# A change to a kernel

A Trainium2 kernel in raw Bass. Each change is traced through the code before it is run; then its result is given, and at the end why.

## The inputs

From the reference program:

~~~python
D_MODEL = 1024
BATCH = 1
SEQ = 256
DEPTH = 2
CHUNK = 64
N_META = 16
SB_HEADS = 8
SB_HEAD_DIM = 64
SB_WIDTH = SB_HEADS * SB_HEAD_DIM
CONV_CH = D_MODEL // 2
CONV_K = 31
D_FF = 2816
Q_BLOCK = 128
NORM_EPS = 1e-6
LN_EPS = 1e-5
IN_SIZES = [SB_WIDTH, SB_WIDTH, SB_WIDTH, CONV_CH, CONV_CH, D_MODEL, D_MODEL]
IN_SPLITS = [int(s) for s in np.cumsum(IN_SIZES)[:-1]]
IN_WIDTH = int(sum(IN_SIZES))
N_MIXERS = 4
RMS_EPS = 1e-6
D_FF_2 = ((8 * D_MODEL // 3 + 255) // 256) * 256
DA_HEAD_DIM = 64
DA_HEADS = D_MODEL // (2 * DA_HEAD_DIM)
DA_QBLOCK = 128
RT_HEADS = 4
RT_KEY_DIM = D_MODEL // RT_HEADS
RT_VAL_DIM = 2 * RT_KEY_DIM
RT_CHUNK = 128
SG_WIDTH = 3 * D_MODEL
SG_GROUPS = 8
SG_CHUNK = 128
LRU_WIDTH = ((4 * D_MODEL // 3 + 255) // 256) * 256
LRU_BLOCK = 128
LRU_BLOCKS = LRU_WIDTH // LRU_BLOCK
CONV_WIDTH = 4
RG_C = 8.0
_drawn_inputs = setup_inputs
def setup_inputs(seed=0):
    out = dict(first_inputs(seed))
    for name, value in second_inputs(seed + 1).items():
        if name != "x":
            out[name + "_2"] = value
    return out
def setup_inputs(seed=0):
    import zlib
    import numpy as np
    out = dict(_drawn_inputs(seed))
    spreads = {}
    factors = {'ffn1_norm_2': 3.791,
     'ffn2_norm_2': 5.923,
     'da_q_gain_2': 4.668,
     'da_k_gain_2': 5.247,
     'da_subln_2': 10.688,
     'rt_subln_2': 58.0}
    for name, (base, spread) in spreads.items():
        noise = np.random.default_rng([zlib.crc32(name.encode()), seed]).standard_normal(out[name].shape)
        drawn = base * np.exp(spread * noise) if base else spread * noise
        out[name] = __import__('jax').numpy.asarray(drawn.astype(out[name].dtype))
    for name, factor in factors.items():
        out[name] = (out[name] * factor).astype(out[name].dtype)
    return out
~~~

## The kernel

This version passes the check below. Parts that the changes do not touch are left out, as marked.

~~~python
import math
from contextlib import ExitStack
import numpy as np
import concourse.bass as bass
from concourse import mybir
D = 1024
KD = D // 128
META = 16
SEQ = 256
T = META + SEQ
FF = 2816
FT = FF // 128
# ... lines 13 to 15 left out
RING = 4
CONV_K = 31
CH = 4
SB_HEADS = 8
# ... lines 20 to 35 left out
def bases():
    out, p, p8, p11, a, f = [], 0, 0, 0, 0, 0
    for kind in PHASES:
        out.append(dict(P=p, P8=p8, P11=p11, A=a, F=f))
        for count, cols in STREAM[kind]:
            p += count
            if cols == K8:
                p8 += count
            else:
                p11 += count
        a += ACCS[kind]
        f += FT if kind == "ffn" else 0
    return out, p, p8, p11
BASE, PANELS, PANELS8, PANELS11 = bases()
COLS = [c for kind in PHASES for count, c in STREAM[kind] for _ in range(count)]
LN_EXP, SILU = "natural_log_exp_and_others", "silu_and_others"
def first_col(y):
    return 0 if y <= LAST_MIX else META
def u_base(y):
# ... lines 55 to 73 stand in the diff
    ALU = mybir.AluOpType
    ACT = mybir.ActivationFunctionType
    AX = mybir.AxisListType
    ctx = ExitStack()
    with ctx:
        def sb(name, shape, dt=f32, where=None):
            return (where or ctx).enter_context(nc.sbuf_tensor(name, shape, dt))
        def sem(name):
            return ctx.enter_context(nc.semaphore(name))
# ... lines 83 to 88 left out
        sq = sb("sq", [128, T])
        ssq = sb("ssq", [128, T])
        R = sb("R", [128, T])
        epsilons = sb("epsilons", [128, 3])
        rms_eps, ln_eps, one = (epsilons[:, i:i + 1] for i in range(3))
        consts = sb("consts", [128, CONSTS, 128])
        mean_d, mean_512, mean_128, mean_64, ident, ones_f, tri_f = (consts[:, i, :] for i in range(7))
        ones_r = sb("ones_r", [128, 128], f32r)
        tri_r = sb("tri_r", [128, 128], f32r)
        ident_r = sb("ident_r", [128, 128], f32r)
        mask_r = sb("mask_r", [128, 2, 128], f32r)
        gain = sb("gain", [128, len(PHASES), KD])
        both_gains = sb("both_gains", [128, KD])
        sgain = sb("sgain", [128, 2 * CH * (CONV_K + 3) + 3 + 16])
        lam_in = sb("lam_in", [128, 4, 64])
        lam_p = sb("lam_p", [128, 2, 64])
        lam2 = sb("lam2", [128, 5])
        C0 = 2 * CH * (CONV_K + 3)
        def conv_w(l, c, k):
            return sgain[:, (l * CH + c) * (CONV_K + 3) + k:(l * CH + c) * (CONV_K + 3) + k + 1]
# ... lines 109 to 121 left out
        with ExitStack() as area:
            proj = sb("proj", [128, 36, T], f32, area)
            cpad = sb("cpad", [128, CH, CPAD + T], f32, area)
            qk = sb("qk", [128, 16, T], f32r, area)
            v_hi = sb("v_hi", [128, 3, 512], f32r, area)
            v_lo = sb("v_lo", [128, 3, 512], f32r, area)
            ez = sb("ez", [128, SW], f32, area)
            nlk = sb("nlk", [128, SW], f32, area)
            ex = sb("ex", [128, SW], f32, area)
            lk_hi = sb("lk_hi", [128, SW], f32r, area)
            lk_lo = sb("lk_lo", [128, SW], f32r, area)
            at_hi = sb("at_hi", [128, 2, SW], f32r, area)
            at_lo = sb("at_lo", [128, 2, SW], f32r, area)
            ao_hi = sb("ao_hi", [128, 4, T], f32r, area)
            ao_lo = sb("ao_lo", [128, 4, T], f32r, area)
            tprod = sb("tprod", [128, TAP_RING, T], f32, area)
        with ExitStack() as area:
            dist = sb("dist", [128, 384], f32, area)
            dqk = sb("dqk", [128, 2, 2, SEQ], f32, area)
            dsq = sb("dsq", [128, 2, SEQ], f32, area)
            drq = sb("drq", [128, 2, SEQ], f32, area)
            dn = sb("dn", [128, 2, SEQ], f32, area)
            dn_hi = sb("dn_hi", [128, 2, SEQ], f32r, area)
# ... lines 145 to 181 left out
        bank = [ctx.enter_context(nc.psum_tensor(f"bank{i}", [128, 512], f32)) for i in range(8)]
        NORM = bank[7]
        raw_loaded = [sem(f"raw_loaded{i}") for i in range(RING)]
        hi_ready, lo_ready, panel_used = sem("hi_ready"), sem("lo_ready"), sem("panel_used")
        a_evac = sem("a_evac")
        h_done, u_hi_ready, u_ready = sem("h_done"), sem("u_hi_ready"), sem("u_ready")
        sq_done, ssq_done = sem("sq_done"), sem("ssq_done")
        norm_full, log_done, R_ready, eps_set = (sem(s) for s in ("norm_full", "log_done", "R_ready", "eps_set"))
        gains_joined, R_joined = sem("gains_joined"), sem("R_joined")
        silu_done, prod_done = sem("silu_done"), sem("prod_done")
        hid_hi_ready, hid_ready = sem("hid_hi_ready"), sem("hid_ready")
        gain_loaded, const_loaded, const_r = (sem(s) for s in ("gain_loaded", "const_loaded", "const_r"))
        x_loaded = [sem(f"x_loaded{i}") for i in range(2)]
        lam_step, lam_exp, table_loaded, stored = (sem(s) for s in ("lam_step", "lam_exp", "table_loaded", "stored"))
        pad_done, b_gate, cin_done, tap_done, tap_product, pool_tap_done = (
# ... lines 197 to 202 stand in the diff
            sem(s) for s in ("r2_log", "d_ro_log", "d_rq_log", "r_ro_log"))
        qk_hi_ready, qk_ready, vt_full, v_hi_ready, v_ready = (
            sem(s) for s in ("qk_hi_ready", "qk_ready", "vt_full", "v_hi_ready", "v_ready"))
        z_full, az_done, e_done, l_done, nlk_done = (
            sem(s) for s in ("z_full", "az_done", "e_done", "l_done", "nlk_done"))
        lk_hi_ready, lk_ready, c_full = (sem(s) for s in ("lk_hi_ready", "lk_ready", "c_full"))
        at_hi_ready, at_ready = (sem(s) for s in ("at_hi_ready", "at_ready"))
        o_full, ao_hi_ready, ao_ready = (sem(s) for s in ("o_full", "ao_hi_ready", "ao_ready"))
        d_sq_done, d_qksum, d_rq_done, d_n_done, d_n_hi, d_n_ready = (
            sem(s) for s in ("d_sq_done", "d_qksum", "d_rq_done", "d_n_done", "d_n_hi", "d_n_ready"))
        d_vt_full, d_v_hi, d_v_ready, d_s_full, d_sc_done, d_max_done = (
            sem(s) for s in ("d_vt_full", "d_v_hi", "d_v_ready", "d_s_full", "d_sc_done", "d_max_done"))
        d_nmax, d_exps, d_rec, d_c1, d_t1, d_a_done = (
            sem(s) for s in ("d_nmax", "d_exps", "d_rec", "d_c1", "d_t1", "d_a_done"))
# ... lines 217 to 229 left out
        def width(y):
            return T - first_col(y)
# ... lines 232 to 236 left out
        def act_split(act, n, it=0):
            if not isinstance(it, int) or n < PANELS:
                act.wait_ge(raw_loaded[n % RING], 16 * (n // RING + 1) + 16 * it)
                if n >= RING:
                    act.wait_ge(panel_used, n - RING + 1 + RING * it)
                act.activation(whi[:, n % RING, 0:COLS[n]], raw[:, n % RING, 0:COLS[n]],
                               ACT.Copy).then_inc(hi_ready, 1)
# ... lines 244 to 250 left out
        def act_update(act, y, f):
# ... lines 252 to 256 left out
            act.activation(u_hi[:, f, win(y)], h[:, f, win(y)], ACT.Copy,
                           scale=norm_gain(y, f)).then_inc(u_hi_ready, 1)
# ... lines 259 to 301 left out
        def act_rsqrt(act, out, src, eps, log_done, count, done):
            act.activation(out, src, ACT.Ln, bias=eps).then_inc(log_done, 1)
            act.wait_ge(log_done, count)
            act.activation(out, out, ACT.Exp, scale=-0.5).then_inc(done, 1)
# ... lines 306 to 344 left out
        def _(pe):
            def ffn(y):
                b, N, W = BASE[y], width(y), win(y)
                slow = y == 0
                def gate_up(it, norm=False):
                    for j in range(RING):
# ... lines 351 to 354 left out
                        for k in range(KD):
# ... lines 356 to 359 left out
                            mm = products(pe, bank[g % 4][:, 0:N], n % RING, k, u_hi[:, k, W],
# ... lines 361 to 373 left out
            def out_proj(y, n0, per_tile, tiles, x, ready, count, N, lag=3):
                group = RING // per_tile
                with pe.Fori(0, KD // group) as it:
                    for j in range(group):
                        pe.wait_ge(h_done, KD * (y + 1) + j - 1 + group * it)
                        for q in range(per_tile):
                            n = n0 + per_tile * j + q
                            pe.wait_ge(lo_ready, n + 1 + RING * it)
                            for k in range(tiles):
                                K, last = q * tiles + k, per_tile * tiles - 1
                                if j == 0 and (K == 0 or K > last - lag):
                                    pe.wait_ge(ready, count - (lag if K == 0 else last - K))
                                mm = products(pe, bank[4 + j % 2][:, 0:N], n % RING, k, *x(K),
                                              K == 0, K == last)
                            mm.then_inc(panel_used, 1)
            def mix(y, l):
                b = BASE[y]
                P, A = b["P"], b["A"]
                W2, N2 = win(y + 1), width(y + 1)
                flat = qk[:, :, :].rearrange("p a t -> p (a t)")
                def in_panel(j, cols=T):
                    pe.wait_ge(lo_ready, P + j + 1)
                    pe.wait_ge(a_evac, A + j - MIX_BANKS + 1)
                    for k in range(KD):
                        if j == 0 and k in (0, KD - 2, KD - 1):
                            pe.wait_ge(u_ready, u_base(y) + (KD - 2 if k == 0 else k + 1))
                        mm = products(pe, bank[j % MIX_BANKS][:, 0:cols], (P + j) % RING, k, u_hi[:, k, T - cols:T],
# ... lines 401 to 410 stand in the diff
                    z = bank[6 + hd % 2]
                    for i, (s0, c0, w) in enumerate(S_TILES):
                        for n, (kt, qt) in enumerate(((0, 8), (0, 12), (4, 8))):
                            ks, qs = (kt + f) * T + s0, (qt + f) * T + s0
                            pe.matmul(z[:, c0:c0 + w], flat[rows, ks:ks + 128], flat[rows, qs:qs + w],
                                      start=(i == 0 and n == 0), stop=False, skip_group_check=True)
                    (_, a0, _), (_, a1, _), (_, a2, last) = S_TILES
                    whole = z[:, :]
                    two = bass.AP(whole.tensor, whole.offset + a0, [whole.ap[0], [a1 - a0, 2], [1, 128]])
                    pe.matmul(two, ident_r[:, :], mask_r[:, :, :], start=False, stop=False, skip_group_check=True)
                    pe.matmul(z[:, a2:a2 + last], ident_r[:, :], mask_r[:, 0, 0:last], start=False, stop=True,
                              skip_group_check=True).then_inc(z_full, 1)
                def transpose_v():
# ... lines 424 to 430 stand in the diff
                        mm.then_inc(vt_full, 1)
                def suffix_sums(hd):
                    pe.wait_ge(lk_ready, SB_HEADS * l + hd + 1)
                    for n, lk in enumerate((lk_hi, lk_lo)):
                        for i, (s0, c0, w) in enumerate(S_TILES):
                            for i2, (s2, c2, w2) in enumerate(S_TILES[i:]):
                                at = c0 + s2 - s0
                                mm = pe.matmul(bank[6 + hd % 2][:, at:at + w2], (ones_r if i2 else tri_r)[:, :],
                                               lk[:, c2:c2 + w2], start=False, stop=(n == 1), skip_group_check=True)
# ... lines 440 to 445 stand in the diff
                    for i, (s0, c0, w) in enumerate(S_TILES):
                        for n, (vv, at) in enumerate(((v_hi, at_hi), (v_hi, at_lo), (v_lo, at_hi))):
                            mm = pe.matmul(bank[5][:, s0:T], vv[:, i, cols], at[:, hd % 2, c0:c0 + w],
# ... lines 449 to 480 stand in the diff
                    for p in range(4):
                        n = P + 36 + 4 * part + p
                        pe.wait_ge(lo_ready, n + 1)
                        if p == 0:
                            if part == 1:
                                pe.wait_ge(ao_ready, SB_HEADS * (l + 1))
                        for ff in range(2):
                            g = 36 + 8 * part + 2 * p + ff
                            pe.wait_ge(a_evac, A + g - MIX_BANKS + 1)
                            for k in range(4):
                                if part == 0 and p == 0 and ff == 0:
                                    pe.wait_ge(co_ready, CH * l + k + 1)
                                x_hi, x_lo = ((qk[:, k, W2], qk[:, KD + k, W2]),
                                              (ao_hi[:, k, W2], ao_lo[:, k, W2]))[part]
                                mm = products(pe, bank[g % MIX_BANKS][:, 0:N2], n % RING, 4 * ff + k, x_hi,
# ... lines 496 to 499 left out
            def in_panel2(y, j):
# ... lines 501 to 503 left out
                for k in range(KD):
                    if j == 0 and k in (0, KD - 2, KD - 1):
                        pe.wait_ge(u_ready, u_base(y) + (KD - 2 if k == 0 else k + 1))
                    mm = products(pe, bank[panel_bank(j)][:, 0:SEQ], (b["P"] + j) % RING, k, u_hi[:, k, META:T],
                                  u_lo[:, k, META:T], k == 0, k == KD - 1)
                mm.then_inc(panel_used, 1)
            def da(y):
                b = BASE[y]
                def out_tiles(f0, f1, k0, k1):
# ... lines 513 to 515 left out
                    for f in range(f0, f1):
# ... lines 517 to 519 left out
                        for k in range(k0, k1):
                            first = f % 2 == 0 and k == 0
                            w_h, w_l = (w[:, n % RING, k * 128:k * 128 + 128] for w in (whi, wlo))
                            for i, (w, x) in enumerate(((w_h, dy_hi), (w_h, dy_lo), (w_l, dy_hi))):
                                mm = pe.matmul(bank[f // 2][:, SEQ * (f % 2):SEQ * (f % 2) + SEQ], w, x[:, k, :],
                                               start=(first and i == 0), stop=(k == KD - 1 and i == 2),
                                               skip_group_check=True)
# ... lines 527 to 667 left out
        def _(act):
# ... lines 669 to 714 left out
            def mix(y, l):
                b = BASE[y]
                P, A, H = b["P"], b["A"], SB_HEADS * l
                W2, N2 = win(y + 1), width(y + 1)
                act_norm(act, y)
                f0, taps, first = T - N2, len(POOL_CONV) * CONV_K, len(POOL_CONV)
                state = {"tap": first}
                def tap_products(count):
                    for i in range(state["tap"], min(state["tap"] + count, taps)):
                        c, k = pool_tap(i)
                        if i < 2 * first:
                            act.wait_ge(cin_done, CH * l + c + 1)
                        m = i - first
                        if m >= TAP_RING:
                            act.wait_ge(pool_tap_done, taps * l + i - TAP_RING + 1)
                        elif l > 0:
                            act.wait_ge(pool_tap_done, taps * l)
# ... lines 732 to 752 stand in the diff
                def co_hi(c):
                    act.wait_ge(ysilu, CH * l + c + 1)
                    act.activation(qk[:, c, W2], proj[:, A_SLOT + c, W2], ACT.Copy).then_inc(co_hi_ready, 1)
                for t in range(SB_HEADS + 3):
                    if t < SB_HEADS:
                        act.wait_ge(z_full, H + t + 1)
                        if t >= 1:
                            act.wait_ge(nlk_done, H + t)
                        act.activation(ez[:, :], bank[6 + t % 2][:, 0:SW], ACT.Abs).then_inc(az_done, 1)
                        act.wait_ge(az_done, H + t + 1)
                        act.activation(ez[:, :], ez[:, :], ACT.Exp, scale=-1.0).then_inc(e_done, 1)
                        act.wait_ge(e_done, H + t + 1)
                        act.activation(ez[:, :], ez[:, :], ACT.Ln, bias=one).then_inc(l_done, 1)
                    if t >= 3:
                        hd = t - 3
                        rows = slice(64 * (hd % 2), 64 * (hd % 2) + 64)
# ... lines 769 to 795 stand in the diff
                        if hd >= 1:
                            act.wait_ge(at_ready, H + hd)
                        act.activation(ex[:, :], bank[6 + hd % 2][:, 0:SW], ACT.Exp)
# ... lines 799 to 819 stand in the diff
                    for f in (2 * p, 2 * p + 1):
                        act.wait_ge(m_done, KD * l + f + 1)
                        act.activation(qk[:, f, W2], proj[:, G_SLOT + f, W2], ACT.Copy).then_inc(m_hi_ready, 1)
                act_split(act, P + 43 + RING)
                out_proj(y, P + 44, 1)
            def da(y):
                b = BASE[y]
                P, A = b["P"], b["A"]
                act_norm(act, y)
                def normed_hi(hd):
                    act.wait_ge(d_on_done, hd + 1)
                    act.activation(dy_hi[:, hd, :], don[:, :], ACT.Copy).then_inc(d_y_hi, 1)
                for t in range(DA_HEADS + 3):
                    if 2 <= t <= DA_HEADS + 1:
                        act.wait_ge(d_nmax, t - 1)
                        for i, (c0, w) in enumerate(((0, 128), (128, 256))):
                            for m in range(2):
                                j = 2 * i + m
                                act.activation(dp[:, m, c0:c0 + w], dsc[:, m, c0:c0 + w], ACT.Exp,
                                               bias=dst[:, 4 + j:5 + j], accum_out=dst[:, 8 + j:9 + j])\
# ... lines 840 to 871 left out
            def rt(y):
                b = BASE[y]
                P, A = b["P"], b["A"]
# ... lines 875 to 938 left out
        def _(dve):
# ... lines 940 to 954 left out
            def out_proj(y, n0, per_tile, factor, N, sources=None):
                W = win(y if N == width(y) else y + 1)
# ... lines 957 to 969 left out
            def ffn(y):
# ... lines 971 to 989 left out
                with dve.Fori(0, FT // 2 - 1) as it:
                    for p in range(2):
                        tile(b["P"] + 2 * p, b["A"] + 2 * p, b["F"] + p, 2 * it + p, p, it, False)
                for p in range(2):
                    f = FT - 2 + p
                    tile(b["P"] + 2 * f, b["A"] + 2 * f, b["F"] + f, f, p, 0, True)
                out_proj(y, b["P"] + 2 * FT, 2, 0.5, N)
            def mix(y, l):
                b = BASE[y]
                P, A, H = b["P"], b["A"], SB_HEADS * l
                W2, N2 = win(y + 1), width(y + 1)
                cacc = proj[:, A_SLOT:A_SLOT + CH, :]
                state = {"tap": 0}
                def read_out(j):
# ... lines 1004 to 1010 stand in the diff
                        dve.tensor_tensor(dst, src, R[:, T - cols:T], ALU.mult).then_inc(a_evac, 1)
                    dve_split(dve, P + j + RING)
                def taps(count):
                    total, f0 = len(DVE_CONV) * CONV_K, T - N2
                    for i in range(state["tap"], min(state["tap"] + count, total)):
                        c, k = DVE_CONV[i % len(DVE_CONV)], i // len(DVE_CONV)
                        acc = bank[TAP_BANK + i % len(DVE_CONV)][:, 0:N2]
                        if k == 0:
                            dve.wait_ge(cin_done, CH * l + c + 1)
                            dve.tensor_scalar(acc, cpad[:, c, f0:T], conv_w(l, c, 0),
                                              conv_w(l, c, CONV_K), ALU.mult, ALU.add).then_inc(tap_done, 1)
                        else:
                            dve.wait_ge(tap_done, total * l + i - len(DVE_CONV) + 1)
                            dve.scalar_tensor_tensor(out=acc if k < CONV_K - 1 else cacc[:, c, W2],
                                                     in0=cpad[:, c, f0 + k:k + T], scalar=conv_w(l, c, k), in1=acc,
                                                     op0=ALU.mult, op1=ALU.add).then_inc(tap_done, 1)
                        state["tap"] = i + 1
                if l == 0:
                    dve.wait_ge(const_loaded, CONST_LOADS * 16)
                    dve.tensor_copy(ones_r[:, :], ones_f).then_inc(const_r, 1)
                    dve.tensor_copy(tri_r[:, :], tri_f).then_inc(const_r, 1)
# ... lines 1032 to 1060 stand in the diff
                        hd = t - 3
                        rows = slice(64 * (hd % 2), 64 * (hd % 2) + 64)
# ... lines 1063 to 1079 stand in the diff
                            dve.wait_ge(lk_ready, H + t)
# ... lines 1081 to 1087 stand in the diff
                        dve.wait_ge(pool_tap_done, len(POOL_CONV) * CONV_K * (l + 1))
# ... lines 1089 to 1115 stand in the diff
                    for f in (2 * p, 2 * p + 1):
                        m = proj[:, G_SLOT + f, W2]
                        dve.wait_ge(a_evac, A + 44 + f + 1)
                        dve.tensor_tensor(m, m, proj[:, G_SLOT + KD + f, W2], ALU.add).then_inc(m_done, 1)
                    if p < 3:
                        dve_split(dve, P + 40 + p + RING)
                    for f in (2 * p, 2 * p + 1):
                        dve.wait_ge(m_hi_ready, KD * l + f + 1)
                        dve.tensor_tensor(qk[:, KD + f, W2], proj[:, G_SLOT + f, W2], qk[:, f, W2],
                                          ALU.subtract).then_inc(m_ready, 1)
                dve_split(dve, P + 43 + RING)
                out_proj(y, P + 44, 1, 1.0, N2)
            def da(y):
                b = BASE[y]
                P, A, W = b["P"], b["A"], win(y)
# ... lines 1131 to 1133 left out
                def read_out(j, dst):
                    dve.wait_ge(panel_used, P + j + 1)
                    dve.tensor_tensor(dst, bank[j % 2][:, 0:SEQ], R[:, W], ALU.mult).then_inc(a_evac, 1)
                    dve_split(dve, P + j + RING)
# ... lines 1138 to 1209 left out
            def rt(y):
                b = BASE[y]
                P, A, W = b["P"], b["A"], win(y)
# ... lines 1213 to 1301 left out
        def _(pool):
# ... lines 1303 to 1308 left out
            for y, kind in enumerate(PHASES):
# ... lines 1310 to 1314 left out
                if kind == "mix":
                    l, W2 = layer, win(y + 1)
# ... lines 1317 to 1319 left out
                    def taps(count):
                        total, first = len(POOL_CONV) * CONV_K, len(POOL_CONV)
                        for i in range(state["tap"], min(state["tap"] + count, total)):
                            c, k = pool_tap(i)
                            acc = proj[:, A_SLOT + c, W2]
                            if k == 0:
                                pool.wait_ge(cin_done, CH * l + c + 1)
                                pool.tensor_scalar(acc, cpad[:, c, T - width(y + 1):T], conv_w(l, c, 0),
                                                   conv_w(l, c, CONV_K), ALU.mult, ALU.add).then_inc(pool_tap_done, 1)
                            else:
                                pool.wait_ge(tap_product, (total - first) * l + i - first + 1)
                                pool.wait_ge(pool_tap_done, total * l + i - first + 1)
                                pool.tensor_tensor(acc, acc, tprod[:, (i - first) % TAP_RING, W2], ALU.add)\
                                    .then_inc(pool_tap_done, 1)
                            state["tap"] = i + 1
                    taps(len(POOL_CONV) * CONV_K)
                    pool.wait_ge(pool_tap_done, len(POOL_CONV) * CONV_K * (l + 1))
                    pool.wait_ge(tap_done, len(DVE_CONV) * CONV_K * (l + 1))
                    for c in range(1, CH):
                        if c > 1:
# ... lines 1340 to 1345 stand in the diff
SMALLS = 2 * CH * (CONV_K + 3) + 3 + 16
CONST_LOADS = 3
CONSTS = 9
def tables():
    p = np.arange(128)[:, None]
    c = np.arange(128)[None, :]
    one = np.ones((128, 128))
    parts = [one / D, one / 512, one / 128, (p // 64 == c // 64) / 64.0, p == c, -one, -1.0 * (p >= c)]
    far = 1e30
    parts += 2 * [np.where(c > p, 0.0, -far)]
    for d in (p - c, 128 + p - np.arange(256)[None, :],
              np.arange(256)[None, :] - p, c - p):
        parts.append(np.where(d >= 0, d, far))
    return np.ascontiguousarray(np.concatenate([np.asarray(x, np.float64) for x in parts], 1), np.float32)
def kernel(**inputs):
    import numpy as _np
    import concourse.bacc as _bacc
# ... lines 1363 to 1365 left out
    def panels(w, tiles):
        K, F = w.shape
        parts = K // 128 // tiles
        return w.reshape(parts, tiles, 128, F // 128, 128).transpose(3, 0, 2, 1, 4)            .reshape(F // 128 * parts, 128, tiles * 128)
# ... lines 1370 to 1372 left out
    p8, p11 = [], []
    def feed_forward(gate, up, down):
        p8.append(_np.stack([panels(gate, 8), panels(up, 8)], 1).reshape(-1, 128, K8))
        p11.append(panels(down, HALF))
# ... lines 1377 to 1383 stand in the diff
        w = x["ffn1_w_in_2"][l]
        feed_forward(w[:, :FF], w[:, FF:], x["ffn1_w_out_2"][l])
        if l == 0:
            w = panels(x["da_w_in_2"][0], 8)
            p8.append(w.reshape(3, DA_HEADS, 128, K8).transpose(1, 0, 2, 3).reshape(24, 128, K8))
            p8.append(panels(x["da_w_out_2"][0], 8))
        else:
            w = panels(x["rt_w_in_2"][0], 8)
            order = [t for h in range(RT_HEADS) for t in (2 * h, 2 * h + 1, 8 + 2 * h, 9 + 2 * h, *range(16 + 4 * h, 20 + 4 * h))]
            p8.append(w[order + list(range(32, 48))])
            p8.append(panels(x["rt_w_out_2"][0], 8))
# ... lines 1395 to 1421 left out
~~~

## The check

Each version is built for the chip and then run in the instruction-level simulator with its race detector on. The run must end, and the outputs must be finite and agree with the reference within bounds. A version can fail by a data race, a semaphore race, a deadlock, NaN or inf, wrong values, a read of memory that it has not written, or a refusal by the build. The simulator fills memory that was never written with NaN and refuses most reads of bytes that still belong to an earlier tile. The race detector takes semaphore waits and drains, with what follows from them, as order. Queue order serves between TensorE's matmuls and transposes, except in the row-tile case below; on another engine it does not order a compute instruction's write after an earlier compute instruction's read, whatever the distance. It also counts as data races, when nothing orders them, two engines on one PSUM bank and 32-partition quadrant, reads included; two matmuls from different row tiles of one tiling mode into one bank and quadrant; and two Pool instructions in which different Q7 cores both read or both write the same 16 partitions, the cores being counted from each operand's start partition. A wait on an engine's compute instruction covers its earlier compute instructions. Most reads of SBUF or PSUM bytes last written under another tensor's name are refused, padding included.

## Change 1, to the kernel above

~~~diff
--- before.py
+++ after.py
@@ -55,19 +55,23 @@
     return KD * (y if y <= FINAL else y - 1)
 S_TILES = [(0, 0, T), (128, T, T - 128), (256, T + T - 128, T - 256)]
 SW = S_TILES[2][1] + S_TILES[2][2]
-PLACE = [*range(12, 20), *range(8, 12), *range(0, 8), *range(28, 36), *range(20, 28)]
+QK_PLACE = [t for f in range(4) for t in (f, 4 + f)]
+PLACE = [*range(12, 20), *range(8, 12), *QK_PLACE, *range(28, 36), *range(20, 28)]
+FIRST_PANELS = 16
+IN_PANELS = 36
 A_SLOT, B_SLOT, V_SLOT, Q_SLOT, K_SLOT, G_SLOT = 12, 16, 8, 0, 4, 20
 CPAD = CONV_K - 1
-DVE_CONV, DVE_TAPS, DVE_HEAD_TAPS = (0, 1), 1, 4
-POOL_CONV, POOL_TAPS, POOL_HEAD_TAPS = (2, 3), 2, 3
+DVE_CONV, DVE_TAPS, DVE_HEAD_TAPS = (0, 1), 2, 4
+POOL_CONV, POOL_TAPS, POOL_HEAD_TAPS = (2, 3), 2, 4
+NORM_HEAD = SB_HEADS - 1
 MIX_BANKS = 3
+V_BANKS = (6, 7, 5)
 TAP_BANK = 3
 FOUR_BANKS = 8 * (RT_HEADS + 1)
 TAP_RING = 4
-GATES_AT = [1] * 10 + [1, 0, 1, 0, 1, 0, 1, 1, 1, 0]
-def gate_panels(half):
-    n = sum(GATES_AT[:half])
-    return range(20 + n, 20 + n + GATES_AT[half]) if half < len(GATES_AT) else range(0)
+def head_panel(half):
+    j = FIRST_PANELS + half
+    return range(j, j + 1) if j < IN_PANELS else range(0)
 def build(nc, w8, w11, xT, small, cst, lam, outT):
     f32 = mybir.dt.float32
     f32r = mybir.dt.float32r
@@ -197,6 +201,7 @@
             sem(s) for s in ("pad_done", "b_gate", "cin_done", "tap_done", "tap_product", "pool_tap_done"))
         ysum_step, mu_full, yc_done, ysq_done = (sem(s) for s in ("ysum_step", "mu_full", "yc_done", "ysq_done"))
         var_full, r2_done, yn_done, ysilu = (sem(s) for s in ("var_full", "r2_done", "yn_done", "ysilu"))
+        ysq_sum = sem("ysq_sum")
         co_hi_ready, co_ready, m_done = (sem(s) for s in ("co_hi_ready", "co_ready", "m_done"))
         m_hi_ready, m_ready, gate_done = (sem(s) for s in ("m_hi_ready", "m_ready", "gate_done"))
         r2_log, d_ro_log, d_rq_log, r_ro_log = (
@@ -401,10 +406,11 @@
                                       u_lo[:, k, T - cols:T], k == 0, k == KD - 1)
                     mm.then_inc(panel_used, 1)
                 def scores(hd):
+                    pe.wait_ge(qk_ready, 8 * l + 2 * (hd // 2) + 2)
                     if hd == 0:
-                        pe.wait_ge(qk_ready, 8 * (l + 1))
-                        pe.wait_ge(v_ready, 3 * (l + 1))
                         pe.wait_ge(const_r, 4)
+                    if hd < 2:
+                        pe.wait_ge(v_ready, 3 * l + hd + 1)
                     if SB_HEADS * l + hd > 1:
                         pe.wait_ge(at_hi_ready, SB_HEADS * l + hd - 1)
                     rows, f = slice(64 * (hd % 2), 64 * (hd % 2) + 64), hd // 2
@@ -424,7 +430,7 @@
                     pe.wait_ge(const_loaded, CONST_LOADS * 16)
                     pe.wait_ge(a_evac, A + 12)
                     vf = proj[:, :, :].rearrange("p a t -> p (a t)")
-                    for i, (bk, (s0, _, _)) in enumerate(zip((5, 6, 7), S_TILES)):
+                    for bk, (s0, _, _) in zip(V_BANKS, S_TILES):
                         for f in range(4):
                             at = (V_SLOT + f) * T + s0
                             mm = pe.transpose(bank[bk][:, f * 128:f * 128 + 128], vf[:, at:at + 128], ident)
@@ -440,6 +446,8 @@
                     mm.then_inc(c_full, 1)
                 def weighted_values(hd):
                     pe.wait_ge(at_ready, SB_HEADS * l + hd + 1)
+                    if hd == 0:
+                        pe.wait_ge(v_ready, 3 * (l + 1))
                     if hd > 0:
                         pe.wait_ge(ao_ready, SB_HEADS * l + hd)
                     cols = slice(128 * (hd // 2), 128 * (hd // 2) + 128)
@@ -449,32 +457,28 @@
                                            start=(i == 0 and n == 0), stop=(i == 2 and n == 2),
                                            skip_group_check=True)
                     mm.then_inc(o_full, 1)
-                for j in range(20):
+                for j in range(FIRST_PANELS):
                     in_panel(j)
                     if j == 0:
                         pe_norm(pe, y)
                     if j == 12:
                         transpose_v()
                 for t in range(SB_HEADS + 2):
-                    if 1 <= t < SB_HEADS:
+                    if t < SB_HEADS:
                         scores(t)
-                    if t == SB_HEADS + 1:
-                        pe.wait_ge(ysq_done, CH * (l + 1))
-                        for c in range(CH):
-                            mm = pe.matmul(bank[TAP_BANK + 1][:, 0:N2], mean_512, cpad[:, c, CPAD:CPAD + N2],
-                                           start=(c == 0), stop=(c == CH - 1))
-                        mm.then_inc(var_full, 1)
-                    for j in gate_panels(2 * t):
-                        in_panel(j, cols=N2)
-                    if t == 0:
-                        scores(t)
+                    for j in head_panel(2 * t):
+                        in_panel(j, cols=T if j < 20 else N2)
+                    if t == NORM_HEAD + 1:
+                        pe.wait_ge(ysq_sum, 3 * (l + 1))
+                        pe.matmul(bank[TAP_BANK + 1][:, 0:N2], mean_512, cpad[:, 0, CPAD:CPAD + N2],
+                                  start=True, stop=True).then_inc(var_full, 1)
                     if 1 <= t <= SB_HEADS:
                         suffix_sums(t - 1)
-                    if t == SB_HEADS:
+                    if t == NORM_HEAD:
                         pe.wait_ge(ysum_step, 3 * (l + 1))
                         pe.matmul(bank[TAP_BANK][:, 0:N2], mean_512, sq[:, W2], start=True, stop=True).then_inc(mu_full, 1)
-                    for j in gate_panels(2 * t + 1):
-                        in_panel(j, cols=N2)
+                    for j in head_panel(2 * t + 1):
+                        in_panel(j, cols=T if j < 20 else N2)
                     if t >= 2:
                         weighted_values(t - 2)
                 for part in range(2):
@@ -732,21 +736,27 @@
                         act.activation(tprod[:, m % TAP_RING, W2], cpad[:, c, f0 + k:k + T], ACT.Copy,
                                        scale=conv_w(l, c, k)).then_inc(tap_product, 1)
                         state["tap"] = i + 1
-                for j in range(20):
+                def panel(j):
                     act_split(act, P + j + RING)
+                    if 12 <= j < 20:
+                        f = (j - 12) // 2
+                        act.wait_ge(a_evac, A + j + 1)
+                        act.activation(qk[:, f if j % 2 else 8 + f, :], proj[:, PLACE[j], :],
+                                       ACT.Copy).then_inc(qk_hi_ready, 1)
+                def gate_sigmoid(i):
+                    g0, count = (G_SLOT + KD + 2 * i, 22 + 2 * i) if i < 4 else (G_SLOT + 2 * i - KD, 22 + 2 * i)
+                    act.wait_ge(a_evac, A + count)
+                    act.activation(proj[:, g0:g0 + 2, W2], proj[:, g0:g0 + 2, W2], ACT.Sigmoid).then_inc(gate_done, 1)
+                for j in range(FIRST_PANELS):
+                    panel(j)
                     if 4 <= j < 8:
                         act.wait_ge(a_evac, A + j + 1)
                         act.activation(proj[:, B_SLOT + j - 4, :], proj[:, B_SLOT + j - 4, :],
                                        ACT.Sigmoid).then_inc(b_gate, 1)
-                    if j == 14:
-                        for i, bk in enumerate((5, 6, 7)):
+                    if j == 13:
+                        for i, bk in enumerate(V_BANKS):
                             act.wait_ge(vt_full, 3 * l + i + 1)
                             act.activation(v_hi[:, i, :], bank[bk][:, :], ACT.Copy).then_inc(v_hi_ready, 1)
-                    if j >= 12:
-                        i = j - 12
-                        act.wait_ge(a_evac, A + j + 1)
-                        act.activation(qk[:, 8 + i if i < 4 else i - 4, :], proj[:, PLACE[j], :],
-                                       ACT.Copy).then_inc(qk_hi_ready, 1)
                     if j >= 9:
                         tap_products(POOL_TAPS)
                 act.preload_act_table_set(LN_EXP)
@@ -769,27 +779,18 @@
                         act.wait_ge(o_full, H + hd + 1)
                         act.activation(ao_hi[rows, hd // 2, :], bank[5][rows, 0:T], ACT.Copy)\
                            .then_inc(ao_hi_ready, 1)
-                    if t == SB_HEADS + 1:
-                        act.wait_ge(var_full, l + 1)
-                        act_rsqrt(act, sq[:, W2], bank[TAP_BANK + 1][:, 0:N2], ln_eps, r2_log, l + 1, r2_done)
-                        act.preload_act_table_set(SILU)
-                        for c in range(CH):
-                            act.wait_ge(yn_done, CH * l + c + 1)
-                            act.activation(proj[:, A_SLOT + c, W2], proj[:, A_SLOT + c, W2], ACT.Silu,
-                                           scale=conv_w(l, c, CONV_K + 1), bias=conv_w(l, c, CONV_K + 2))\
-                               .then_inc(ysilu, 1)
-                            if c > 0:
-                                co_hi(c - 1)
-                        co_hi(CH - 1)
-                    for j in gate_panels(2 * t):
-                        act_split(act, P + j + RING)
-                    if t < SB_HEADS:
+                    for j in head_panel(2 * t):
+                        panel(j)
+                    if t < NORM_HEAD:
                         tap_products(POOL_HEAD_TAPS)
                     if t < SB_HEADS:
                         act.wait_ge(nlk_done, H + t + 1)
                         if t >= 1:
                             act.wait_ge(c_full, H + t)
                         act.activation(lk_hi[:, :], nlk[:, :], ACT.Copy).then_inc(lk_hi_ready, 1)
+                    if t == NORM_HEAD + 1:
+                        act.wait_ge(var_full, l + 1)
+                        act_rsqrt(act, sq[:, W2], bank[TAP_BANK + 1][:, 0:N2], ln_eps, r2_log, l + 1, r2_done)
                     if 1 <= t <= SB_HEADS:
                         hd = t - 1
                         act.wait_ge(c_full, H + t)
@@ -799,21 +800,33 @@
                         if hd >= 2:
                             act.wait_ge(o_full, H + hd - 1)
                         act.activation(at_hi[:, hd % 2, :], bank[6 + hd % 2][:, 0:SW], ACT.Exp).then_inc(at_hi_ready, 1)
-                    if t == SB_HEADS:
+                    if t == NORM_HEAD:
                         for c in range(CH):
                             act.wait_ge(yc_done, CH * l + c + 1)
                             act.activation(cpad[:, c, CPAD:CPAD + N2], proj[:, A_SLOT + c, W2], ACT.Square)\
                                .then_inc(ysq_done, 1)
-                    for j in gate_panels(2 * t + 1):
-                        act_split(act, P + j + RING)
-                    if t < SB_HEADS:
+                    if t == NORM_HEAD + 1:
+                        act.preload_act_table_set(SILU)
+                    for j in head_panel(2 * t + 1):
+                        panel(j)
+                    if t < NORM_HEAD:
                         tap_products(POOL_HEAD_TAPS)
-                    if t >= SB_HEADS + 1:
-                        g0, count = (G_SLOT + KD, 28) if t == SB_HEADS + 1 else (G_SLOT, 36)
-                        act.wait_ge(a_evac, A + count)
-                        act.activation(proj[:, g0:g0 + KD, W2], proj[:, g0:g0 + KD, W2], ACT.Sigmoid).then_inc(gate_done, 1)
+                    if t == NORM_HEAD + 1:
+                        for c in range(CH):
+                            act.wait_ge(yn_done, CH * l + c + 1)
+                            act.activation(proj[:, A_SLOT + c, W2], proj[:, A_SLOT + c, W2], ACT.Silu,
+                                           scale=conv_w(l, c, CONV_K + 1), bias=conv_w(l, c, CONV_K + 2))\
+                               .then_inc(ysilu, 1)
+                            if c > 0:
+                                co_hi(c - 1)
+                        co_hi(CH - 1)
+                        for i in range(2):
+                            gate_sigmoid(i)
+                for i in range(2, 4):
+                    gate_sigmoid(i)
                 for p in range(4):
                     act_split(act, P + 36 + p + RING)
+                    gate_sigmoid(4 + p)
                 for p in range(4):
                     if p < 3:
                         act_split(act, P + 40 + p + RING)
@@ -1004,7 +1017,7 @@
                     dve.wait_ge(panel_used, P + j + 1)
                     cols = T if j < 20 else N2
                     src, dst = bank[j % MIX_BANKS][:, 0:cols], proj[:, PLACE[j], T - cols:T]
-                    if 12 <= j < 16:
+                    if 12 <= j < 20 and j % 2 == 0:
                         dve.scalar_tensor_tensor(out=dst, in0=src, scalar=64 ** -0.5, in1=R[:, :],
                                                  op0=ALU.mult, op1=ALU.mult).then_inc(a_evac, 1)
                     else:
@@ -1032,29 +1045,30 @@
                     dve.tensor_copy(ident_r[:, :], ident).then_inc(const_r, 1)
                     dve.tensor_copy(mask_r[:, :, :], consts[:, 7:9, :]).then_inc(const_r, 1)
                 def qk_lo(i):
-                    hi, lo = (8 + i, 12 + i) if i < 4 else (i - 4, i)
+                    hi, lo = (i // 2, 4 + i // 2) if i % 2 else (8 + i // 2, 12 + i // 2)
                     dve.wait_ge(qk_hi_ready, 8 * l + i + 1)
                     dve.tensor_tensor(qk[:, lo, :], proj[:, PLACE[12 + i], :], qk[:, hi, :],
                                       ALU.subtract).then_inc(qk_ready, 1)
+                def panel(j):
+                    read_out(j)
+                    if 13 <= j < 21:
+                        qk_lo(j - 13)
                 dve.wait_ge(R_ready, y + 1)
-                for j in range(20):
-                    read_out(j)
+                for j in range(FIRST_PANELS):
+                    panel(j)
                     if 5 <= j < 9:
                         c = j - 5
                         dve.wait_ge(b_gate, CH * l + c + 1)
                         dve.wait_ge(pad_done, l + 1)
                         dve.tensor_tensor(cpad[:, c, CPAD:CPAD + T], proj[:, B_SLOT + c, :],
                                           proj[:, A_SLOT + c, :], ALU.mult).then_inc(cin_done, 1)
-                    if j >= 13:
-                        qk_lo(j - 13)
-                    if j == 15:
-                        for i, bk in enumerate((5, 6, 7)):
+                    if j >= 14:
+                        for i in range(1) if j == 14 else range(1, 3):
                             dve.wait_ge(v_hi_ready, 3 * l + i + 1)
-                            dve.tensor_tensor(v_lo[:, i, :], bank[bk][:, :], v_hi[:, i, :],
+                            dve.tensor_tensor(v_lo[:, i, :], bank[V_BANKS[i]][:, :], v_hi[:, i, :],
                                               ALU.subtract).then_inc(v_ready, 1)
-                    if j >= 9:
+                    if j >= 7:
                         taps(DVE_TAPS)
-                qk_lo(7)
                 for t in range(SB_HEADS + 3):
                     par = t % 2
                     if t >= 3:
@@ -1063,17 +1077,13 @@
                         dve.wait_ge(ao_hi_ready, H + hd + 1)
                         dve.tensor_tensor(ao_lo[rows, hd // 2, :], bank[5][rows, 0:T], ao_hi[rows, hd // 2, :],
                                           ALU.subtract).then_inc(ao_ready, 1)
-                    if t == SB_HEADS + 1:
-                        dve.wait_ge(r2_done, l + 1)
-                        for c in range(CH):
-                            dve.wait_ge(yc_done, CH * l + c + 1)
-                            dve.tensor_tensor(cacc[:, c, W2], cacc[:, c, W2], sq[:, W2], ALU.mult).then_inc(yn_done, 1)
+                    if t == NORM_HEAD + 2:
                         for c in range(CH):
                             dve.wait_ge(co_hi_ready, CH * l + c + 1)
                             dve.tensor_tensor(qk[:, KD + c, W2], cacc[:, c, W2], qk[:, c, W2],
                                               ALU.subtract).then_inc(co_ready, 1)
-                    for j in gate_panels(2 * t):
-                        read_out(j)
+                    for j in head_panel(2 * t):
+                        panel(j)
                     if t < SB_HEADS:
                         dve.wait_ge(l_done, H + t + 1)
                         if t >= 1:
@@ -1081,7 +1091,10 @@
                         dve.scalar_tensor_tensor(out=nlk[:, :], in0=bank[6 + par][:, 0:SW], scalar=0.0, in1=ez[:, :],
                                                  op0=ALU.max, op1=ALU.add).then_inc(nlk_done, 1)
                         taps(DVE_HEAD_TAPS)
-                    if t == SB_HEADS:
+                    if t < SB_HEADS:
+                        dve.wait_ge(lk_hi_ready, H + t + 1)
+                        dve.tensor_tensor(lk_lo[:, :], nlk[:, :], lk_hi[:, :], ALU.subtract).then_inc(lk_ready, 1)
+                    if t == NORM_HEAD:
                         assert state["tap"] == len(DVE_CONV) * CONV_K
                         dve.wait_ge(mu_full, l + 1)
                         dve.wait_ge(tap_done, len(DVE_CONV) * CONV_K * (l + 1))
@@ -1089,27 +1102,29 @@
                         for c in range(CH):
                             dve.tensor_tensor(cacc[:, c, W2], cacc[:, c, W2], bank[TAP_BANK][:, 0:N2], ALU.subtract)\
                                .then_inc(yc_done, 1)
-                    if t < SB_HEADS:
-                        dve.wait_ge(lk_hi_ready, H + t + 1)
-                        dve.tensor_tensor(lk_lo[:, :], nlk[:, :], lk_hi[:, :], ALU.subtract).then_inc(lk_ready, 1)
-                    for j in gate_panels(2 * t + 1):
-                        read_out(j)
+                    if t == NORM_HEAD + 1:
+                        dve.wait_ge(r2_done, l + 1)
+                        for c in range(CH):
+                            dve.wait_ge(yc_done, CH * l + c + 1)
+                            dve.tensor_tensor(cacc[:, c, W2], cacc[:, c, W2], sq[:, W2], ALU.mult).then_inc(yn_done, 1)
+                    for j in head_panel(2 * t + 1):
+                        panel(j)
                     if 1 <= t <= SB_HEADS:
                         dve.wait_ge(at_hi_ready, H + t)
                         dve.tensor_tensor(at_lo[:, 1 - par, :], ex[:, :], at_hi[:, 1 - par, :],
                                           ALU.subtract).then_inc(at_ready, 1)
-                    if t < SB_HEADS:
+                    if t < NORM_HEAD:
                         taps(DVE_HEAD_TAPS)
                 for p in range(4):
                     dve.wait_ge(panel_used, P + 36 + p + 1)
                     for f in (2 * p, 2 * p + 1):
                         gate = proj[:, G_SLOT + KD + f, W2]
-                        dve.wait_ge(gate_done, 2 * l + 1)
+                        dve.wait_ge(gate_done, 8 * l + p + 1)
                         dve.tensor_tensor(gate, gate, bank[(36 + f) % MIX_BANKS][:, 0:N2], ALU.mult).then_inc(a_evac, 1)
                     dve_split(dve, P + 36 + p + RING)
                 for p in range(4):
                     dve.wait_ge(panel_used, P + 40 + p + 1)
-                    dve.wait_ge(gate_done, 2 * l + 2)
+                    dve.wait_ge(gate_done, 8 * l + 4 + p + 1)
                     for f in (2 * p, 2 * p + 1):
                         m = proj[:, G_SLOT + f, W2]
                         dve.tensor_tensor(m, m, bank[(44 + f) % MIX_BANKS][:, 0:N2], ALU.mult).then_inc(a_evac, 1)
@@ -1340,6 +1355,13 @@
                             pool.wait_ge(ysum_step, 3 * l + c - 1)
                         pool.tensor_tensor(sq[:, W2], sq[:, W2] if c > 1 else proj[:, A_SLOT, W2],
                                            proj[:, A_SLOT + c, W2], ALU.add).then_inc(ysum_step, 1)
+                    N2 = width(y + 1)
+                    for c in range(1, CH):
+                        pool.wait_ge(ysq_done, CH * l + c + 1)
+                        if c > 1:
+                            pool.wait_ge(ysq_sum, 3 * l + c - 1)
+                        pool.tensor_tensor(cpad[:, 0, CPAD:CPAD + N2], cpad[:, 0, CPAD:CPAD + N2],
+                                           cpad[:, c, CPAD:CPAD + N2], ALU.add).then_inc(ysq_sum, 1)
                 if y + 1 < len(PHASES):
                     pool_update(pool, y + 1)
 GAINS = len(PHASES) * KD
@@ -1377,7 +1399,7 @@
     for l in range(2):
         feed_forward(x["ffn1_w_gate"][l], x["ffn1_w_up"][l], x["ffn1_w_down"][l])
         w = panels(x["w_in"][l], 8)
-        p8.append(w[[*range(12, 20), *range(8, 12), *range(0, 8), *range(28, 36), *range(20, 28)]])
+        p8.append(w[PLACE])
         p8.extend([pairs(x["w_conv_out"][l]), pairs(x["w_attn_out"][l]), panels(x["w_out"][l], 8)])
         feed_forward(x["ffn2_w_gate"][l], x["ffn2_w_up"][l], x["ffn2_w_down"][l])
     for l in range(2):
~~~

### Trace

**Step 1. Hunks in order.**
- Constants: `QK_PLACE` interleaves Q and K in `PLACE`; 16 first panels plus one `head_panel` per half head up to panel 35; tap counts raised; `V_BANKS = (6, 7, 5)`; `NORM_HEAD = 7`.
- New semaphore `ysq_sum`.
- PE `scores`: waits on `qk_ready` per pair of heads and on `v_ready` in steps.
- PE `transpose_v`: banks 6, 7, 5. `weighted_values(0)` waits for all of `v_ready`.
- PE head loop: scores first, one variance matmul at t=8, mean matmul at t=7, panels 16 to 35 spread over the heads.
- ACT: `panel(j)` with the hi copies to `qk`; `gate_sigmoid` in eight parts; squares at t=7; rsqrt and SiLU at t=8.
- DVE: scale on even j in 12..19; `qk_lo` remapped and partly in the head loop; `v_lo` split over j=14 and 15; taps from j=7; yn at t=8; `gate_done` in steps of 8.
- Pool: three adds of squares into `cpad[:, 0]`.
- Host: weights ordered by `PLACE`.

**Step 2. Does the interleaving agree everywhere?** Panel 12 goes to slot 0 (Q, scaled), panel 13 to slot 4 (K), panel 14 to slot 1, panel 19 to slot 7. ACT puts even j in `qk` 8+f and odd j in f. `qk_lo(1)` gives (0, 4) and `qk_lo(6)` gives (11, 15). `scores` takes K hi at 0, K lo at 4, Q hi at 8 and Q lo at 12. The host's `p8.append(w[PLACE])` matches, so the mapping is consistent.

**Step 3. V banks.** Bank 6 is copied by ACT, then subtracted by DVE after `v_hi_ready`, giving `v_ready` 1; bank 7 gives 2 and bank 5 gives 3. Scores(0) writes bank 6 after 1, scores(1) bank 7 after 2, and `weighted_values(0)` writes bank 5 after 3. DVE's wait carries ACT's read with it. Closed by `pe.wait_ge(v_ready, 3 * l + hd + 1)`.

**Step 4. Are all bytes that scores(0) reads written by `qk_ready` 2?** On layer 0 the wait is `8 * 0 + 2 * 0 + 2 = 2`, so `qk_lo(0)` and `qk_lo(1)` are finished. These fill slots 8, 12, 0 and 4, with T = 272 columns each.

The stationary operand is `flat[rows, ks:ks + 128]` with `ks = (kt + f) * T + s0`. By tile, for f=0:
- s0=0: columns 0 to 127 of the slot, inside.
- s0=128: columns 128 to 255, inside.
- s0=256: columns 256 to 383, but the slot ends at 272. The last 112 columns are columns 0 to 111 of the next slot.

The moving operand has width w=16 on the last tile and stays inside. The key operand is always 128 wide. So for kt=0 scores(0) also reads slot 1 (K hi of pair 1), and for kt=4 it reads slot 5 (K lo of pair 1).

**Step 5. Who writes slot 5, and when?** `qk_lo(i)` with i=3 has hi, lo = (1, 5). It is called from DVE's `panel(16)`, since `13 <= j < 21` gives i = j-13. Before it, `read_out(16)` waits for `panel_used` P+17, which PE raises in `in_panel(16)`. On PE, iteration t=0 runs `scores(t)` first and `head_panel(0)`, panel 16, after it. Hence on layer 0 slot 5 cannot have been written when scores(0) reads it, on any schedule. In the removed version `pe.wait_ge(qk_ready, 8 * (l + 1))` covered this overrun; the new wait does not.

The mask cannot rescue it: `mask_r[:, 0, 0:last]` adds -1e30 to key rows at or above the query, which hides finite leftovers in rows 16 to 127, while a NaN stays a NaN after the addition. If an earlier phase used these bytes under another name, the read is refused. No printed line gives `qk` an earlier writer on layer 0; only the mix code writes it in what is printed.

**Step 6. Slot 1.** ACT writes it in `panel(15)`, after `a_evac` A+16. Scores(0) waits only for `qk_ready` 2, `const_r` 4 and `v_ready` 1, and all of these can be met at DVE's j=14. Nothing orders that write with PE's read: it is a race too. After `v_ready` 1 PE has six matmuls before the first overrun, while DVE still has two taps and `read_out(15)` before ACT may copy. The read probably comes first and also finds unwritten columns. Scores(2) overruns similarly into slots 2 and 6: slot 6 is `qk_lo(5)`, in panel 18, with only `qk_ready` 4 waited for. Pair 3 overruns into slots 4 and 8, both long written.

**Step 7. Does the head loop stall?** At t=7 PE waits for `ysum_step`. ACT's products run 14 by j=15, then 8 per head, reaching 62 at t=5; DVE's taps are 18, then 8 per head, and also end at t=5. The assert at t=7 holds. PE's mean matmul comes after suffix_sums(6), and ACT's at_hi(6) precedes its `yc_done` wait, so DVE and ACT advance. At t=8 the variance matmul needs `ysq_sum` 3, which comes from squares of t=7. No cycle appears.

**Step 8. Pool sum.** For c=1 it waits `ysq_done` 2, for c=2 `ysq_done` 3 and `ysq_sum` 1. PE waits for 3. The operands are SBUF, which Pool may access; the sum times 1/512 equals the former four-matmul group. ACT's squares overwrite `cpad` after all taps, through `yc_done`, `mu_full` and `ysum_step`. Sound.

**Step 9. Gates and tables.** `gate_sigmoid(0)` covers slots 28, 29 at count 22, and `gate_sigmoid(7)` slots 26, 27 at 36. DVE's `8 * l + p + 1` and `8 * l + 4 + p + 1` match. The last Exp is at_hi(7), before the SILU preload; later copies are ordinary Copy activations. `co_hi` overwrites K slots after `z_full` 8. These hold.

**Step 10. Weighing.** The fault that every schedule contains is scores(0)'s third product on the last key tile, reading slot 5 before its writer can run; the first product's overrun into slot 1 comes before it. The slot 1 race sits on the same overrun; only which of its two accesses comes first is schedule dependent. Forecast: a read of memory not yet written, on layer 0 at scores(0).

Verdict before the run: it reads memory that it has not written, or goes out of bounds (chance of passing: 4 in 100).

### Result

The version read memory that it had not written, or went out of bounds.

~~~text
RuntimeError: Attempt to read data for sbuf tensor qk (id: 37) accessed memory that's potentially conflicting with
  - hid_lo (line 84, 
~~~

## Trying a fix

Steps 4 and 5 found the overread: `qk` is the tensor that `scores(0)` overreads, and `hid_lo` is the earlier name on the bytes it reads in slot 1. The message is cut there. The repair must finish the next pair before each score; admitting panel 16 to the first loops avoids a cycle through `dve_split` and `z_full`.

~~~diff
--- before.py
+++ after.py
@@ -58,5 +58,5 @@
 QK_PLACE = [t for f in range(4) for t in (f, 4 + f)]
 PLACE = [*range(12, 20), *range(8, 12), *QK_PLACE, *range(28, 36), *range(20, 28)]
-FIRST_PANELS = 16
+FIRST_PANELS = 17
 IN_PANELS = 36
 A_SLOT, B_SLOT, V_SLOT, Q_SLOT, K_SLOT, G_SLOT = 12, 16, 8, 0, 4, 20
@@ -407,5 +407,5 @@
                     mm.then_inc(panel_used, 1)
                 def scores(hd):
-                    pe.wait_ge(qk_ready, 8 * l + 2 * (hd // 2) + 2)
+                    pe.wait_ge(qk_ready, 8 * l + min(2 * (hd // 2) + 4, 8))
                     if hd == 0:
                         pe.wait_ge(const_r, 4)
@@ -1063,5 +1063,5 @@
                         dve.tensor_tensor(cpad[:, c, CPAD:CPAD + T], proj[:, B_SLOT + c, :],
                                           proj[:, A_SLOT + c, :], ALU.mult).then_inc(cin_done, 1)
-                    if j >= 14:
+                    if 14 <= j < 16:
                         for i in range(1) if j == 14 else range(1, 3):
                             dve.wait_ge(v_hi_ready, 3 * l + i + 1)
~~~

`scores(0)` now waits for `qk_lo(3)`, which fills slot 5 after slot 1, and DVE reaches it in its first loop. Pair 1 waits for 6, pairs 2 and 3 for 8. The bound on j keeps `v_ready` at three per layer. Panels 17 to 35 fit halves 0 to 18 with the same lags. A stall through a left-out line, or a second fault hidden by the first, is the remaining risk. Chance of passing: 82 in 100.

The patched version passed the check.

The run confirms that the longer wait ends the refused read and that no hidden fault shows; it was not run on a chip. It cures the fault. It gives up starting `scores(0)` ahead of panel 16. "The repair must finish the next pair before each score" is too strong: pair 3 has no next pair and waits for 8, and a key read kept inside its slot would need no such wait. From `scores(2)` on, the wait for `at_hi_ready` already orders the overrun, so only `scores(0)` and `scores(1)` needed the longer wait. The cycle through `dve_split` and `z_full` rests on the body of `dve_split`, which is left out. With 16 first panels the printed lines show a shorter one: `scores(0)` would wait for `qk_lo(3)` in DVE's `panel(16)`, whose `read_out(16)` first waits for the `panel_used` that PE raises only after `scores(0)`.

## Why change 1 failed

Rule, from the check's text and the message: most reads of bytes last written under another tensor's name are refused, this matmul operand's too, even if a mask would hide them. Before the change `pe.wait_ge(qk_ready, 8 * (l + 1))` covered the overrun.

By the code, old finite values would be swamped by -1e30 in rows 16 to 127, so a chip would likely give the same numbers (not run); a NaN pattern there would survive.

The trace in hindsight. Steps 4 and 5 decided it. Step 4's "These fill slots 8, 12, 0 and 4" credits too much to `qk_lo`: it writes only slots 12 and 4, and waits for the ACT copies that write 8 and 0. Step 6 is false in "with only `qk_ready` 4 waited for": `scores(2)` also waits for `at_hi_ready` 1. ACT issues that after waiting `nlk_done` 2, which DVE gives after `panel(18)` and its `qk_lo(5)`, so slot 6 is ordered. Step 7's "reaching 62" is 60 products; the tap index starts at 2 and ends at 62. Step 5 left open whether the bytes had another owner: they did, so they were stale, not NaN-filled. The slot 1 race that step 6 named is closed in the patched version, since `qk_lo(3)` waits for `qk_hi_ready` 4, which covers ACT's write of slot 1. The message names `hid_lo`, whose bytes hold slot 1's overrun and not slot 5's, so it was the read into slot 1 that was refused.

To carry over. When a wait for all of a buffer is narrowed to the parts an instruction seems to need, compute the last column of each fixed-width read, here 128 columns from 256 in a 272-column slot, and find who writes the overrun before that read.
